# A change to a kernel

A Trainium2 kernel in raw Bass. Each change is traced through the code before it is run; then its result is given, and at the end why.

## The inputs

From the reference program:

~~~python
D_MODEL = 1024
BATCH = 1
SEQ = 512
DEPTH = 2
DEC_BATCH = 8
DEC_SEQ = 16
PAST_LEN = 128
CHUNK = 64
QBLOCK = 128
PLE_DIM = 256
H_RET = 8
DK_RET = D_MODEL // H_RET
DV_RET = 2 * DK_RET
RET_QK = H_RET * DK_RET
RET_V = H_RET * DV_RET
RET_IN = 2 * RET_QK + 2 * RET_V
H_SB = 16
HD_SB = D_MODEL // H_SB
D_FF = 2816
N_RET_LAYERS = (DEPTH + 1) // 2
N_SB_LAYERS = DEPTH // 2
ROPE_BASE = 10000.0
EPS = 1e-6
GN_EPS = 1e-5
kernel_name = 'retnet_stickbreaking_macaron_stream_step'
F32 = jnp.float32
_drawn_inputs = setup_inputs
def setup_inputs(seed: int = 0) -> dict:
    key = jax.random.key(seed)
    ks = jax.random.split(key, 24)
    def nrm(k, shape, scale):
        return jax.random.normal(k, shape, F32) * scale
    def gain(k, shape):
        return 1.0 + 0.02 * jax.random.normal(k, shape, F32)
    return {
        'x_prompt': nrm(ks[0], (BATCH, SEQ, D_MODEL), 1.0),
        'x_sample': nrm(ks[1], (DEC_BATCH, DEC_SEQ, D_MODEL), 1.0),
        'p_prompt': nrm(ks[2], (DEPTH, BATCH, SEQ, PLE_DIM), 1.0),
        'p_sample': nrm(ks[3], (DEPTH, DEC_BATCH, DEC_SEQ, PLE_DIM), 1.0),
        'state_ret': nrm(ks[4], (N_RET_LAYERS, DEC_BATCH, H_RET, DK_RET, DV_RET), 0.5),
        'cache_sb_k': nrm(ks[5], (N_SB_LAYERS, DEC_BATCH, PAST_LEN, H_SB, HD_SB), 1.0),
        'cache_sb_v': nrm(ks[6], (N_SB_LAYERS, DEC_BATCH, PAST_LEN, H_SB, HD_SB), 1.0),
        'norm_ffn_a': gain(ks[7], (DEPTH, D_MODEL)),
        'w_ffn_a_gu': nrm(ks[8], (DEPTH, D_MODEL, 2 * D_FF), D_MODEL ** -0.5),
        'w_ffn_a_down': nrm(ks[9], (DEPTH, D_FF, D_MODEL), D_FF ** -0.5),
        'norm_mix': gain(ks[10], (DEPTH, D_MODEL)),
        'ret_w_in': nrm(ks[11], (N_RET_LAYERS, D_MODEL, RET_IN), D_MODEL ** -0.5),
        'ret_w_out': nrm(ks[12], (N_RET_LAYERS, RET_V, D_MODEL), RET_V ** -0.5),
        'sb_w_qkv': nrm(ks[13], (N_SB_LAYERS, D_MODEL, 3 * H_SB * HD_SB), D_MODEL ** -0.5),
        'sb_w_out': nrm(ks[14], (N_SB_LAYERS, H_SB * HD_SB, D_MODEL), (H_SB * HD_SB) ** -0.5),
        'norm_ffn_b': gain(ks[15], (DEPTH, D_MODEL)),
        'w_ffn_b_gu': nrm(ks[16], (DEPTH, D_MODEL, 2 * D_FF), D_MODEL ** -0.5),
        'w_ffn_b_down': nrm(ks[17], (DEPTH, D_FF, D_MODEL), D_FF ** -0.5),
        'norm_ple': gain(ks[18], (DEPTH, D_MODEL)),
        'ple_w_gate': nrm(ks[19], (DEPTH, D_MODEL, D_MODEL), D_MODEL ** -0.5),
        'ple_w_proj': nrm(ks[20], (DEPTH, PLE_DIM, D_MODEL), PLE_DIM ** -0.5),
        'norm_final': gain(ks[21], (D_MODEL,)),
    }
def setup_inputs(seed=0):
    import zlib
    import numpy as np
    out = dict(_drawn_inputs(seed))
    spreads = {}
    factors = {'norm_ffn_a': 4.548,
     'norm_ffn_b': 6.433,
     'norm_ple': 64.0,
     'norm_final': 7.512,
     'cache_sb_k': 8.0,
     'cache_sb_v': 4.305}
    for name, (base, spread) in spreads.items():
        noise = np.random.default_rng([zlib.crc32(name.encode()), seed]).standard_normal(out[name].shape)
        drawn = base * np.exp(spread * noise) if base else spread * noise
        out[name] = __import__('jax').numpy.asarray(drawn.astype(out[name].dtype))
    for name, factor in factors.items():
        out[name] = (out[name] * factor).astype(out[name].dtype)
    return out
~~~

## The kernel

This version passes the check below. Parts that the changes do not touch are left out, as marked.

~~~python
import concourse.bass as bass
from concourse import mybir
from contextlib import ExitStack
P = 128
D = 1024
KT = D // P
SEQ, STREAMS, STEP = 512, 8, 16
TOK = SEQ + STREAMS * STEP
TT = TOK // P
HALF = TOK // 2
H_RET, DV = 8, 256
H_SB, HD = 16, 64
PAIRS = H_SB * HD // P
D_FF = 2816
PIECES = (8, 8, 6)
assert sum(PIECES) * P == D_FF
FFN_SLOTS = sum(2 * nf + KT for nf in PIECES)
RET_SLOTS, SB_SLOTS, PLE_SLOTS = 64, 32, 10
N_SLOTS = 4 * FFN_SLOTS + RET_SLOTS + SB_SLOTS + 2 * PLE_SLOTS
CREDIT = 4
EPS, GN_EPS = 1e-6, 1e-5
ZC = 1536
ZB = {(0, 0): (0, 0), (0, 1): (0, 512), (0, 3): (0, 896), (0, 2): (0, 1024), (1, 2): (0, 1280),
      (1, 0): (1, 0), (1, 1): (1, 512), (1, 3): (1, 896)}
ZW = [SEQ - P * _b for _b in range(4)]
Z_PAST, Z_NEW = 1024, 1280
RET_USES = []
# ... lines 28 to 31 left out
RET_USES += ["TO10", "TO11"] + [f"w{d}" for d in range(KT)]
def _sb_half_uses(r, a):
    out = [f"{n}{r}{h}" for n in "qkv" for h in "ab"]
    return out + [f"RA{a}", f"T{r}", f"RB{a}", f"AA{a}", f"AB{a}", f"ZA{r}", f"AS{a}", f"ZB{r}"]
def _w_uses(n):
    return [f"{n}{d}{h}" for d in range(KT) for h in "ab"]
SB_PRE = [f"{n}0{h}" for n in "qkv" for h in "ab"] + ["T0", "ZA0", "ZB0"]
SB_BODY = _sb_half_uses(1, 0) + _sb_half_uses(2, 1) + _w_uses("w")
SB_LAST = _sb_half_uses(1, 0) + _w_uses("y") + ["RA1", "RB1", "AA1", "AB1", "AS1"] + _w_uses("w")
SB_STEPS = H_SB // 4 - 1
def units(uses, use=None):
    upto = uses if use is None else uses[:uses.index(use) + 1]
    return sum(0 if u[0] in "ZR" else 2 if u[0] == "T" or u[:2] == "AS" else 1 for u in upto)
SB_FILLS = len(SB_PRE) + SB_STEPS * len(SB_BODY) + len(SB_LAST)
SB_UNITS = units(SB_PRE) + SB_STEPS * units(SB_BODY) + units(SB_LAST)
class At:
    def __init__(self, phases):
        self.of = []
        n = fill = unit = fed = g = ple = 0
        for i, ph in enumerate(phases):
            self.of.append(dict(i=i, kind=ph, n=n, fill=fill, unit=unit, fed=fed, g=g, ple=ple, norm=i,
                                ss=3 if ph == "sb" else unit % 4,
                                last=i == len(phases) - 1,
                                split_p=ph == "ffn" and phases[i + 1:i + 2] == ["ple"],
                                mixed=phases[i - 1] if i and phases[i - 1] in ("ret", "sb") else None))
            slots = {"ffn": FFN_SLOTS, "ret": RET_SLOTS, "sb": SB_SLOTS, "ple": PLE_SLOTS}[ph]
            fills = {"ffn": FFN_SLOTS, "ret": 4 * len(RET_USES), "sb": SB_FILLS, "ple": 16}[ph]
            units = {"ffn": FFN_SLOTS, "ret": 4 * len(RET_USES), "sb": SB_UNITS, "ple": 16}[ph]
            n, fill, unit, fed = n + slots, fill + fills, unit + units + 1, fed + KT
            g += sum(PIECES) * (ph == "ffn")
            ple += ph == "ple"
        self.n, self.fill, self.unit, self.fed = n, fill, unit, fed
def trunk(nc, phases, xT, pT, gains, wst, ones_d, ident_d, negtri_d, cs_d, dec_d, rmask_d, smask_d, gpow_d,
          bmask_d, bcap_d, st_d, kc_d, vc_d, y_o, stp_o, sts_o, k_o, v_o):
    F, R = mybir.dt.float32, mybir.dt.float32r
    ALU, ACT = mybir.AluOpType, mybir.ActivationFunctionType
# ... lines 68 to 71 left out
    with ctx:
        def sb(name, shape, dt=F, on=ctx):
            return on.enter_context(nc.sbuf_tensor(name, shape, dt))
# ... lines 75 to 132 left out
        ps = ctx.enter_context(nc.psum_tensor("ps", [P, 8, 512], F))
        def sem(name):
            return ctx.enter_context(nc.semaphore(name))
# ... lines 136 to 142 left out
        s_fill = sem("s_fill")
# ... lines 144 to 150 left out
        s_free = sem("s_free")
# ... lines 152 to 158 left out
        def apart(eng):
            eng.sem_inc(s_apart, 1)
        def halves(ap):
            return ap.rearrange("p (b c) -> p b c", b=2)
        def acc(u):
            return ps[:, 2 * u:2 * u + 2, 0:HALF]
        def flat(u):
            return ps[:, 2 * u:2 * u + 2, :].rearrange("p b c -> p (b c)")
        def zf(piece):
            return ps[:, 2 + 3 * piece:5 + 3 * piece, :].rearrange("p b c -> p (b c)")
        def by_stream(cols, s):
            return cols.rearrange("p (h s q) -> p h s q", h=2, s=STREAMS)[:, :, s, :]
        def landed(c, m, i=0, per=0):
            n = c["n"] + m
            return n % 4, 16 * (n // 4 + 1) + (4 * per) * i
        def slot_cols(kind, m):
            if kind == "ffn" and m >= FFN_SLOTS - KT:
                return PIECES[2] * P
            return D
        def next_cols(c, m):
            total = {"ffn": FFN_SLOTS, "ret": RET_SLOTS, "sb": SB_SLOTS, "ple": PLE_SLOTS}[c["kind"]]
            if m + 2 < total:
                return slot_cols(c["kind"], m + 2)
            return None if c["last"] else D
        def y_parts(what):
            top, bottom = slice(0, HD), slice(HD, P)
            return {"A": [(top, 0, slice(0, SEQ), slice(0, SEQ))],
                    "B": [(bottom, 1, slice(0, SEQ), slice(0, SEQ))],
                    "S": [(top, 0, slice(0, P), slice(SEQ, TOK)), (bottom, 0, slice(P, 2 * P), slice(SEQ, TOK))]}[what]
# ... lines 188 to 195 left out
            def load(c, m, i=0, per=0, cols=D):
                n = c["n"] + m + per * i
                r, _ = landed(c, m)
                sp.wait_ge(s_wlo, CREDIT + n - 3)
                sp.dma_start(raw[:, r, 0:cols], wst[n, :, 0:cols]).then_inc(s_raw[r], 16)
# ... lines 201 to 221 left out
        def _(pe):
            for s in (s_fill, s_ss, s_row):
                pe.sem_inc(s, CREDIT)
            def mm3(out, wh, wl, xh, xl, start, stop):
                for q, (a, b) in enumerate(((wh, xh), (wh, xl), (wl, xh))):
                    for h in range(2):
                        last = nc.tensor.matmul(out[:, h, :], a, b[:, HALF * h:HALF * (h + 1)],
                                                start=start and q == 0, stop=stop and q == 2,
                                                skip_group_check=True)
                return last
            def project(c, m, i, per, u, blocks, src_hi, src_lo, before=None):
                p = (c["n"] + m) % 2
                for b, (wb, xb) in enumerate(blocks):
                    if before is not None:
                        before(b)
                    last = mm3(acc(u), w_hi[:, p, wb * P:(wb + 1) * P], w_lo[:, p, wb * P:(wb + 1) * P],
                               src_hi[:, xb, :], src_lo[:, xb, :], b == 0, b == len(blocks) - 1)
                last.then_inc(s_fill, 1)
            def sum_squares(c):
                u = c["ss"]
                pe.wait_ge(s_ssum, CREDIT + c["fed"] + KT)
                for h in range(2):
                    last = nc.tensor.matmul(acc(u)[:, h, :], ones[:], ssum[:, HALF * h:HALF * (h + 1)],
                                            start=True, stop=True)
                last.then_inc(s_ss, 1)
            def fed(c):
                return lambda b: pe.wait_ge(s_xlo, CREDIT + c["fed"] + b + 1)
            def ffn(c):
                def step(m, i, per, first=False):
                    n, unit = c["n"] + m + per * i, c["unit"] + 1 + m + per * i
                    pe.wait_ge(s_wlo, CREDIT + n + 1)
                    pe.wait_ge(s_free, CREDIT + (unit - 3 if m > 2 or not first else c["unit"]))
                m = 0
                for nf_at, nf in enumerate(PIECES):
                    def body(i, m=m):
                        for j in range(4):
                            first = isinstance(i, int) and i == 0 and nf_at == 0
                            step(m + j, i, 4, first)
                            project(c, m + j, i, 4, (c["unit"] + 1 + m + j) % 4, [(k, k) for k in range(KT)],
                                    x_hi, x_lo, fed(c) if first and j == 0 else None)
                            if first and j == 1:
                                sum_squares(c)
# ... lines 264 to 271 left out
                    def ready(b, nf=nf, done=done):
                        if b == 0:
                            pe.wait_ge(s_glo, CREDIT + done - 1)
                        if b == nf - 1:
                            pe.wait_ge(s_glo, CREDIT + done)
# ... lines 277 to 315 left out
                            def last_y(b, d=d):
                                if d == 0 and b == 3:
                                    pe.wait_ge(s_ylo, CREDIT + 4 * i + 4)
# ... lines 319 to 379 left out
            def stick(c):
                pe.wait_ge(s_free, CREDIT + c["unit"])
                sum_squares(c)
                def logits(z, par, head, b, z0, start):
                    rows = slice(HD * head, HD * (head + 1))
                    w, end = (P, TOK) if b == 4 else (ZW[b], SEQ)
                    return nc.tensor.matmul(z[:, z0:z0 + w], bk[rows, par, b * P:(b + 1) * P],
                                            bq[rows, par, b * P:end], start=start, stop=False, skip_group_check=True)
                def run(uses, slots, frees, t):
                    for use in uses:
# ... lines 390 to 393 left out
                        if kind in "qkvwy":
# ... lines 395 to 401 left out
                            for n, (wb, xb) in enumerate(blocks):
                                if use == "q0a":
                                    pe.wait_ge(s_xlo, CREDIT + c["fed"] + n + 1)
                                wh, wl = w_hi[:, p, wb * P:(wb + 1) * P], w_lo[:, p, wb * P:(wb + 1) * P]
                                for q, (a, b) in enumerate(((wh, hi), (wh, lo), (wl, hi))):
# ... lines 407 to 412 left out
                        if kind == "T":
                            pe.wait_ge(s_free, CREDIT + frees + units(uses, f"v{r}b"))
                            for k in range(TT):
                                last = nc.tensor.transpose(f[:, k * P:(k + 1) * P], bvt[:, k * P:(k + 1) * P], ident[:])
# ... lines 417 to 421 left out
                        if kind == "Z":
                            pe.wait_ge(s_free, CREDIT + frees + units(uses, f"k{r}b"))
                            if piece == 0:
                                for n, b in enumerate((2, 0, 1, 3)):
# ... lines 426 to 476 left out
                whole = [(k, k) for k in range(KT)]
                def first_slots(kind, r):
                    return "qkv".index(kind), whole, "x"
                def body_slots(kind, r):
                    if kind == "w":
                        return 9 + r // 4, [(2 * (r % 4) + k, k) for k in range(2)], "y"
                    return 3 * r + "qkv".index(kind), whole, "x"
                def last_slots(kind, r):
                    if kind in "yw":
                        return 6 + "yw".index(kind), [(r, "yw".index(kind))], "y"
                    return 3 + "qkv".index(kind), whole, "x"
                frees = c["unit"] + 1
                run(SB_PRE, first_slots, frees, 0)
                frees += units(SB_PRE)
                with pe.Fori(0, SB_STEPS) as t:
                    run(SB_BODY, body_slots, frees + units(SB_BODY) * t, t)
                run(SB_LAST, last_slots, frees + units(SB_BODY) * SB_STEPS, SB_STEPS)
            pe.wait_ge(s_const, 48)
            for c in plan:
                {"ffn": ffn, "ret": ret, "sb": stick, "ple": ple}[c["kind"]](c)
            sum_squares(dict(ss=at.unit % 4, fed=at.fed))
        @block.scalar
        def _(act):
            for s in (s_whi, s_xhi, s_sq, s_root, s_silu, s_sig, s_gate, s_tri, s_ghi, s_phi, s_ohi, s_swap,
                      s_stp, s_sts, s_groot, s_yhi, s_soft, s_lhi, s_att):
                act.sem_inc(s, CREDIT)
            def split_hi(c, m, i, per, fill):
                cols = next_cols(c, m)
                if cols is None:
                    return
                r, value = landed(c, m + 2)
                act.wait_ge(s_raw[r], value + (4 * per) * i)
                act.wait_ge(s_fill, CREDIT + fill)
                nc.scalar.activation(w_hi[:, (c["n"] + m) % 2, 0:cols], raw[:, r, 0:cols], ACT.Copy).then_inc(s_whi, 1)
            def feed(c_fed, norm, d, s, value, hi=True):
                act.wait_ge(s, CREDIT + value)
                if hi:
                    nc.scalar.activation(x_hi[:, d, :], x[:, d, :], ACT.Copy,
                                         scale=gain[:, norm, d:d + 1]).then_inc(s_xhi, 1)
                act.wait_ge(s_ssum, CREDIT + c_fed + d - 1)
                nc.scalar.activation(sq[:, d % 2, :], x[:, d, :], ACT.Square).then_inc(s_sq, 1)
            def root(c):
                act.wait_ge(s_free, CREDIT + c["unit"] + 1)
                nc.scalar.activation(scr[:, 1, :], scr[:, 0, :], ACT.Sqrt).then_inc(s_root, 1)
            def ffn(c):
# ... lines 522 to 524 left out
                if c["mixed"] == "sb":
                    act.wait_ge(s_k_kept, CREDIT + PAIRS)
                    act.wait_ge(s_v_kept, CREDIT + PAIRS)
                m = 0
                o = c["unit"] + 1
# ... lines 530 to 593 left out
                    def fill(use):
                        return c["fill"] + uses.index(use) + n_u * i + 1
                    def free(use):
                        return o + uses.index(use) + n_u * i + 1
                    def to(hh):
                        for j in range(2):
                            act.wait_ge(s_free, CREDIT + free(f"TO{hh}{j}"))
                            nc.scalar.activation(y_hi[:, 2 * hh + j, :], scr[:, 2 + j, :], ACT.Copy).then_inc(s_yhi, 1)
# ... lines 602 to 639 left out
            def stick(c):
# ... lines 641 to 644 left out
                def soft(hh, pair, k, filled):
                    if k == 0:
                        act.wait_ge(s_fill, CREDIT + filled)
                        nc.scalar.activation(e[:, hh, :], zf(hh), ACT.Abs).then_inc(s_soft, 1)
                        return
                    act.wait_ge(s_soft, CREDIT + 6 * pair + 2 * (k - 1) + hh + 1)
                    if k == 1:
                        nc.scalar.activation(e[:, hh, :], e[:, hh, :], ACT.Exp, scale=-1.0).then_inc(s_soft, 1)
                    else:
                        nc.scalar.activation(e[:, hh, :], e[:, hh, :], ACT.Ln, bias=1.0).then_inc(s_soft, 1)
                def soft_rest(pair):
                    for k in (1, 2):
                        for hh in range(2):
                            soft(hh, pair, k, 0)
                def lhi(pair, hh):
                    act.wait_ge(s_sp, CREDIT + 2 * (2 * pair + hh) + 2)
                    nc.scalar.activation(l_hi[:, hh, :], e[:, hh, :], ACT.Copy).then_inc(s_lhi, 1)
                def att(pair, hh):
                    act.wait_ge(s_cap, CREDIT + 2 * pair + hh + 1)
                    nc.scalar.activation(e[:, hh, :], zf(hh), ACT.Exp).then_inc(s_att, 1)
                def yhi(what, a, filled):
                    act.wait_ge(s_fill, CREDIT + filled)
                    for rows, bank, src, dst in y_parts(what):
                        nc.scalar.activation(y_hi[rows, a, dst], ps[rows, bank, src], ACT.Copy).then_inc(s_ohi, 1)
                def section(uses, fills, slot, t, r, a):
                    def fill(use):
                        return fills + uses.index(use) + 1
                    split_hi(c, slot, t, 8, fill(f"q{r}b"))
                    lhi(2 * t + a, 0)
                    lhi(2 * t + a, 1)
                    split_hi(c, slot + 1, t, 8, fill(f"k{r}b"))
                    split_hi(c, slot + 2, t, 8, fill(f"v{r}b"))
                    att(2 * t + a, 0)
                    att(2 * t + a, 1)
                    yhi("A", a, fill(f"AA{a}"))
                    yhi("B", a, fill(f"AB{a}"))
                    soft(0, 2 * t + r, 0, fill(f"ZA{r}"))
                    yhi("S", a, fill(f"AS{a}"))
                    soft(1, 2 * t + r, 0, fill(f"ZB{r}"))
                    soft_rest(2 * t + r)
                fills = c["fill"]
                for m, name in enumerate("qkv"):
                    split_hi(c, m, 0, 0, fills + SB_PRE.index(f"{name}0b") + 1)
                soft(0, 0, 0, fills + SB_PRE.index("ZA0") + 1)
                soft(1, 0, 0, fills + SB_PRE.index("ZB0") + 1)
                soft_rest(0)
                fills += len(SB_PRE)
                with act.Fori(0, SB_STEPS) as t:
                    before = fills + len(SB_BODY) * t
                    section(SB_BODY, before, 3, t, 1, 0)
                    section(SB_BODY, before, 6, t, 2, 1)
                    split_hi(c, 9, t, 8, before + SB_BODY.index("w3b") + 1)
                    split_hi(c, 10, t, 8, before + SB_BODY.index("w7b") + 1)
                fills += len(SB_BODY) * SB_STEPS
                t = SB_STEPS
                section(SB_LAST, fills, 3, t, 1, 0)
                lhi(2 * t + 1, 0)
                lhi(2 * t + 1, 1)
                split_hi(c, 6 + 8 * t, 0, 0, fills + SB_LAST.index("y7b") + 1)
                att(2 * t + 1, 0)
                att(2 * t + 1, 1)
                for what in "ABS":
                    yhi(what, 1, fills + SB_LAST.index(f"A{what}1") + 1)
                frees = c["unit"] + 1 + SB_UNITS - units(SB_LAST)
                for d in range(KT):
                    feed(c["fed"] + KT, c["norm"] + 1, d, s_free, frees + units(SB_LAST, f"w{d}b"))
                split_hi(c, 7 + 8 * t, 0, 0, fills + SB_LAST.index("w7b") + 1)
            act.wait_ge(s_const, 48)
            for n in range(2):
                act.wait_ge(s_raw[n], 16)
                nc.scalar.activation(w_hi[:, n, :], raw[:, n, :], ACT.Copy).then_inc(s_whi, 1)
            for d in range(KT):
                act.wait_ge(s_x, 16 * KT)
# ... lines 718 to 722 left out
        def _(pool):
            for s in (s_ssum, s_rd, s_km, s_qm, s_stp_kept, s_k_kept, s_v_kept):
                pool.sem_inc(s, CREDIT)
            def add_squares(fed, norm):
                for d in range(KT):
                    pool.wait_ge(s_sq, CREDIT + fed + d + 1)
                    if d == 0:
                        pool.wait_ge(s_ss, CREDIT + norm)
                        nc.gpsimd.tensor_copy(ssum[:], sq[:, 0, :]).then_inc(s_ssum, 1)
                    else:
                        pool.wait_ge(s_ssum, CREDIT + fed + d)
                        nc.gpsimd.tensor_tensor(ssum[:], ssum[:], sq[:, d % 2, :], ALU.add).then_inc(s_ssum, 1)
            def ffn(c):
                if c["split_p"]:
                    pool.wait_ge(s_fill, CREDIT + c["fill"])
                    pool.dma_start(p_raw[:], pT[c["ple"]].rearrange("k p t -> p k t")).then_inc(s_p, 16)
            def ret(c):
# ... lines 740 to 748 left out
                nc.gpsimd.memset(qm[:], 0.0)
                pool.wait_ge(s_rstd, CREDIT + 5 * (c["norm"] + 1))
                def decay(h):
                    pool.wait_ge(s_dec, 16 * (h + 1))
                    nc.gpsimd.tensor_tensor(rd[:, 0, :], rd[:, 0, :], rstd[:], ALU.mult)
                    nc.gpsimd.tensor_tensor(rd[:, 1, :], rd[:, 1, :], rstd[:], ALU.mult).then_inc(s_rd, 1)
# ... lines 755 to 790 left out
            def stick(c):
# ... lines 792 to 796 left out
                def load(pair, par):
                    pool.dma_start(kc[:, par, :, :], kc_d[pair]).then_inc(s_kv[par], 16)
                    pool.dma_start(vc[:, par, :, :], vc_d[pair]).then_inc(s_kv[par], 16)
                def store(pair, par, k_free, v_free):
                    pool.wait_ge(s_free, CREDIT + k_free)
                    apart(pool)
                    pool.dma_start(k_o[pair], bk[:, par, :]).then_inc(s_k_out, 16)
                    pool.wait_ge(s_k_out, 16 * pair + 16)
                    pool.sem_inc(s_k_kept, 1)
                    pool.wait_ge(s_free, CREDIT + v_free)
                    apart(pool)
                    pool.dma_start(v_o[pair], bvt[:]).then_inc(s_v_out, 16)
                    pool.wait_ge(s_v_out, 16 * pair + 16)
                    pool.sem_inc(s_v_kept, 1)
                load(0, 0)
                load(1, 1)
                store(0, 0, o + units(SB_PRE, "k0b"), o + units(SB_PRE, "v0b"))
                o += units(SB_PRE)
                fills = c["fill"] + len(SB_PRE)
                with pool.Fori(0, SB_STEPS) as t:
                    for r, a in ((1, 0), (2, 1)):
                        store(2 * t + r, r % 2, o + units(SB_BODY, f"k{r}b") + units(SB_BODY) * t,
                              o + units(SB_BODY, f"v{r}b") + units(SB_BODY) * t)
                        pool.wait_ge(s_fill, CREDIT + fills + SB_BODY.index(f"AS{a}") + 1 + len(SB_BODY) * t)
                        apart(pool)
                        load(2 * t + a + 2, a)
                o += units(SB_BODY) * SB_STEPS
                store(PAIRS - 1, 1, o + units(SB_LAST, "k1b"), o + units(SB_LAST, "v1b"))
                pool.wait_ge(s_k_out, 16 * PAIRS)
                pool.wait_ge(s_v_out, 16 * PAIRS)
            add_squares(0, 0)
            for c in plan:
                {"ffn": ffn, "ret": ret, "sb": stick, "ple": lambda c: None}[c["kind"]](c)
                add_squares(c["fed"] + KT, c["norm"] + 1)
        @block.vector
        def _(dve):
# ... lines 833 to 835 left out
            tt, ts, stt = nc.vector.tensor_tensor, nc.vector.tensor_scalar, nc.vector.scalar_tensor_tensor
            def split_lo(c, m, i, per):
                cols = next_cols(c, m)
                if cols is None:
                    return
                n = c["n"] + m + 2 + per * i
                r, _ = landed(c, m + 2)
                p = (c["n"] + m) % 2
                dve.wait_ge(s_whi, CREDIT + n + 1)
                tt(w_lo[:, p, 0:cols], raw[:, r, 0:cols], w_hi[:, p, 0:cols].bitcast(F), ALU.subtract).then_inc(s_wlo, 1)
            def feed_lo(c_fed, norm, d):
                dve.wait_ge(s_xhi, CREDIT + c_fed + d + 1)
                stt(out=x_lo[:, d, :], in0=x[:, d, :], scalar=gain[:, norm, d:d + 1],
                    in1=x_hi[:, d, :].bitcast(F), op0=ALU.mult, op1=ALU.subtract).then_inc(s_xlo, 1)
            def one_over_rms(c, norm):
                u = c["ss"]
                dve.wait_ge(s_ss, CREDIT + norm + 1)
                ts(halves(scr[:, 0, :]), acc(u), 1.0 / D, EPS, ALU.mult, ALU.add).then_inc(s_free, 1)
                k = 5 * norm
                dve.wait_ge(s_root, CREDIT + norm + 1)
                nc.vector.reciprocal(scr[:, 2, :], scr[:, 1, :]).then_inc(s_rstd, 1)
                dve.wait_ge(s_rstd, CREDIT + k + 1)
# ... lines 858 to 860 left out
                dve.wait_ge(s_rstd, CREDIT + k + 3)
                ts(scr[:, 3, :], scr[:, 1, :], -0.5, 1.5, ALU.mult, ALU.add).then_inc(s_rstd, 1)
                dve.wait_ge(s_rstd, CREDIT + k + 4)
                tt(rstd[:], scr[:, 2, :], scr[:, 3, :], ALU.mult).then_inc(s_rstd, 1)
                dve.wait_ge(s_rstd, CREDIT + k + 5)
            def ffn(c):
                m = 0
                o = c["unit"] + 1
                for nf_at, nf in enumerate(PIECES):
# ... lines 870 to 903 left out
                    if nf_at == 0 and c["split_p"]:
                        dve.wait_ge(s_phi, CREDIT + c["ple"] + 1)
                        tt(p_lo[:], p_raw[:], p_hi[:].bitcast(F), ALU.subtract).then_inc(s_plo, 1)
                    def down(i, j, feed, m=m):
                        u = (o + m + j) % 4
                        d = 4 * i + j
                        dve.wait_ge(s_fill, CREDIT + c["fill"] + m + d + 1)
                        xd = halves(x[:, d, :])
                        stt(out=xd, in0=acc(u), scalar=0.5, in1=xd, op0=ALU.mult, op1=ALU.add).then_inc(s_free, 1)
                        split_lo(c, m + j, i, 4) if not isinstance(i, int) else split_lo(c, m + d, 0, 0)
                        if feed:
                            feed_lo(c["fed"] + KT, c["norm"] + 1, d)
# ... lines 916 to 948 left out
            def ret(c):
# ... lines 950 to 954 left out
                def body(i, last):
                    def u(use):
                        return (o + uses.index(use)) % 4
                    def fill(use):
                        return c["fill"] + uses.index(use) + n_u * i + 1
                    for hh in range(2):
# ... lines 961 to 975 left out
                        def to(ho):
                            for j in range(2):
                                use = f"TO{ho}{j}"
                                dve.wait_ge(s_fill, CREDIT + fill(use))
                                hcount = 2 * i + ho
                                dve.wait_ge(s_gate, CREDIT + 2 * hcount + j + 1)
                                dve.wait_ge(s_ylo, CREDIT + 2 * hcount + j - 1)
                                tt(scr[:, 2 + j, :], flat(u(use))[:, 0:TOK], sg[:, j, :], ALU.mult).then_inc(s_free, 1)
                                dve.wait_ge(s_yhi, CREDIT + 2 * hcount + j + 1)
                                tt(y_lo[:, 2 * ho + j, :], scr[:, 2 + j, :], y_hi[:, 2 * ho + j, :].bitcast(F),
                                   ALU.subtract).then_inc(s_ylo, 1)
# ... lines 987 to 998 left out
                        def by_token(j):
                            use = f"Tv{hh}{j}"
                            dve.wait_ge(s_fill, CREDIT + fill(use))
                            nc.vector.tensor_copy(vn[:, :, j * P:(j + 1) * P],
                                                  flat(u(use))[:, 0:TOK].rearrange("p (t c) -> p t c", t=TT)).then_inc(s_free, 1)
# ... lines 1004 to 1007 left out
                        def gate(j):
                            use = f"g{hh}{j}"
                            dve.wait_ge(s_fill, CREDIT + fill(use))
                            tt(halves(sg[:, j, :]), acc(u(use)), halves(rstd[:]), ALU.mult).then_inc(s_free, 1)
                            split_lo(c, 6 * hh + 4 + j, i, 16)
# ... lines 1013 to 1054 left out
                        for half in range(2):
                            use = f"SS{hh}{half}"
                            dve.wait_ge(s_fill, CREDIT + fill(use))
                            s4 = s0[:, 4 * half:4 * half + 4, :].rearrange("p s c -> p (s c)")
                            tt(s4, s4, flat(u(use)), ALU.add).then_inc(s_free, 1)
                    to(1)
                    for d in range(KT):
                        use = f"w{d}"
                        dve.wait_ge(s_fill, CREDIT + fill(use))
                        xd = halves(x[:, d, :])
                        tt(xd, xd, acc(u(use)), ALU.add).then_inc(s_free, 1)
                        if d % 2:
                            split_lo(c, 12 + d // 2, i, 16)
# ... lines 1068 to 1072 left out
            def stick(c):
                one_over_rms(c, c["norm"])
                dve.wait_ge(s_sb_in, 48)
                def masked(t, piece, table, op):
                    by_bank = t.rearrange("p (b c) -> p b c", b=3)
                    last_two = t[:, 768:ZC].rearrange("p (b c) -> p b c", b=2)[:, :, P:2 * P]
                    if piece == 0:
                        first = by_bank[:, :, 0:P]
                        tt(first, first, table[:, 0:1, :].to_broadcast([P, 3, P]), op)
                        return tt(last_two, last_two, table[:, 0:1, :].to_broadcast([P, 2, P]), op)
                    first, end = by_bank[:, 0:2, 0:P], t[:, Z_NEW + P:ZC]
                    tt(first, first, table[:, 0:1, :].to_broadcast([P, 2, P]), op)
                    tt(last_two, last_two, table[:], op)
                    return tt(end, end, table[:, 1, :], op)
                def softplus(piece, pair):
                    dve.wait_ge(s_soft, CREDIT + 6 * pair + 4 + piece + 1)
                    stt(out=e[:, piece, :], in0=zf(piece), scalar=0.0, in1=e[:, piece, :],
                        op0=ALU.max, op1=ALU.add).then_inc(s_sp, 1)
                    dve.wait_ge(s_sp, CREDIT + 2 * (2 * pair + piece) + 1)
                    masked(e[:, piece, :], piece, bmask, ALU.mult).then_inc(s_sp, 1)
                def llo(piece, pair):
                    dve.wait_ge(s_lhi, CREDIT + 2 * pair + piece + 1)
                    tt(l_lo[:, piece, :], e[:, piece, :], l_hi[:, piece, :].bitcast(F), ALU.subtract).then_inc(s_llo, 1)
                def cap(piece, filled):
                    dve.wait_ge(s_fill, CREDIT + filled)
                    masked(zf(piece), piece, bcap, ALU.min).then_inc(s_cap, 1)
                def ylo(what, pair, a):
                    for n, (rows, bank, src, dst) in enumerate(y_parts(what)):
                        dve.wait_ge(s_ohi, CREDIT + 4 * pair + "ABS".index(what) + n + 1)
                        op = tt(y_lo[rows, a, dst], ps[rows, bank, src], y_hi[rows, a, dst].bitcast(F), ALU.subtract)
                    op.then_inc(s_free, 2 if what == "S" else 1)
                def half(name, pair, par, h, filled):
                    cols = slice(HALF * h, HALF * (h + 1))
# ... lines 1106 to 1123 left out
                            dve.wait_ge(s_v_kept, CREDIT + pair)
                        tt(bvt[:, cols], ps[:, h, 0:HALF], rstd[:, cols], ALU.mult).then_inc(s_free, 1)
                def by_token(par, filled):
                    dve.wait_ge(s_fill, CREDIT + filled)
                    nc.vector.tensor_copy(bv[:, par, :, :].rearrange("p t c -> p (t c)"),
                                          flat(0)[:, 0:TOK]).then_inc(s_free, 2)
                def section(uses, fills, slot, t, r, a):
                    def fill(use):
                        return fills + uses.index(use) + 1
                    pr, pa, par = 2 * t + r, 2 * t + a, r % 2
                    half("q", pr, par, 0, fill(f"q{r}a"))
                    softplus(0, pa)
                    half("q", pr, par, 1, fill(f"q{r}b"))
                    split_lo(c, slot, t, 8)
                    softplus(1, pa)
                    half("k", pr, par, 0, fill(f"k{r}a"))
                    llo(0, pa)
                    half("k", pr, par, 1, fill(f"k{r}b"))
                    llo(1, pa)
                    split_lo(c, slot + 1, t, 8)
                    half("v", pr, par, 0, fill(f"v{r}a"))
                    half("v", pr, par, 1, fill(f"v{r}b"))
                    split_lo(c, slot + 2, t, 8)
                    cap(0, fill(f"RA{a}"))
                    by_token(par, fill(f"T{r}"))
                    cap(1, fill(f"RB{a}"))
                    for what in "ABS":
                        ylo(what, pa, a)
                def add(d, h, filled):
                    cols = slice(HALF * h, HALF * (h + 1))
                    dve.wait_ge(s_fill, CREDIT + filled)
                    tt(x[:, d, cols], x[:, d, cols], ps[:, h, 0:HALF], ALU.add).then_inc(s_free, 1)
                nc.vector.memset(bqs[0:HD, :, 1, :], 0.0)
                nc.vector.memset(bqs[HD:P, :, 0, :], 0.0)
# ... lines 1158 to 1160 left out
                        half(name, 0, 0, h, fills + SB_PRE.index(f"{name}0{'ab'[h]}") + 1)
                    split_lo(c, m, 0, 0)
                by_token(0, fills + SB_PRE.index("T0") + 1)
                fills += len(SB_PRE)
                with dve.Fori(0, SB_STEPS) as t:
                    before = fills + len(SB_BODY) * t
                    section(SB_BODY, before, 3, t, 1, 0)
                    section(SB_BODY, before, 6, t, 2, 1)
                    for d in range(KT):
                        for h in range(2):
                            add(d, h, before + SB_BODY.index(f"w{d}{'ab'[h]}") + 1)
                        if d % 4 == 3:
                            split_lo(c, 9 + d // 4, t, 8)
                fills += len(SB_BODY) * SB_STEPS
                t = SB_STEPS
                section(SB_LAST, fills, 3, t, 1, 0)
                for d in range(KT):
                    for h in range(2):
                        add(d, h, fills + SB_LAST.index(f"y{d}{'ab'[h]}") + 1)
                    if d in (3, 5):
                        softplus(d // 4, 2 * t + 1)
                for hh in range(2):
                    llo(hh, 2 * t + 1)
                split_lo(c, 6 + 8 * t, 0, 0)
                for hh in range(2):
                    cap(hh, fills + SB_LAST.index(f"R{'AB'[hh]}1") + 1)
                for what in "ABS":
                    ylo(what, 2 * t + 1, 1)
                for d in range(KT):
                    for h in range(2):
                        add(d, h, fills + SB_LAST.index(f"w{d}{'ab'[h]}") + 1)
                    feed_lo(c["fed"] + KT, c["norm"] + 1, d)
                split_lo(c, 7 + 8 * t, 0, 0)
            dve.wait_ge(s_const, 48)
            for n in range(2):
                dve.wait_ge(s_whi, CREDIT + n + 1)
                tt(w_lo[:, n, :], raw[:, n, :], w_hi[:, n, :].bitcast(F), ALU.subtract).then_inc(s_wlo, 1)
            for d in range(KT):
                feed_lo(0, 0, d)
# ... lines 1200 to 1207 left out
PHASES = ["ffn", "ret", "ffn", "ple", "ffn", "sb", "ffn", "ple"]
def _slots(w, np):
    k, n = w.shape[0] // P, w.shape[1] // P
    return w.reshape(k, P, n, P).transpose(2, 1, 0, 3)
def _stream(inputs, phases, np):
    out, ffn_at, ret_at, sb_at, ple_at = [], 0, 0, 0, 0
    def put(blocks):
        for b in blocks:
            b = b.reshape(P, -1)
            if b.shape[1] < D:
                b = np.concatenate([b, np.zeros((P, D - b.shape[1]), b.dtype)], 1)
            out.append(b)
    def w_out_part(w, i):
        s = _slots(w[4 * i * P:4 * (i + 1) * P], np)
        put(np.concatenate([s[2 * t], s[2 * t + 1]], 1) for t in range(KT // 2))
    for ph in phases:
# ... lines 1224 to 1241 left out
        elif ph == "sb":
            s = _slots(inputs["sb_w_qkv"][sb_at], np)
            w = _slots(inputs["sb_w_out"][sb_at], np)
            def qkv(p):
                put([s[p], s[8 + p], s[16 + p]])
            qkv(0)
            for t in range(SB_STEPS):
                qkv(2 * t + 1)
                qkv(2 * t + 2)
                put(np.concatenate([w[d][:, 2 * t:2 * t + 2] for d in range(4 * m, 4 * m + 4)], 1) for m in range(2))
            qkv(PAIRS - 1)
            put(np.concatenate([w[d][:, p:p + 1] for d in range(KT)], 1) for p in (PAIRS - 2, PAIRS - 1))
            sb_at += 1
        else:
            s = _slots(inputs["ple_w_proj"][ple_at], np)
            put(np.concatenate([s[4 * m + t] for t in range(4)], 1) for m in range(2))
            put(_slots(inputs["ple_w_gate"][ple_at], np))
            ple_at += 1
    return np.stack(out)
def _constants(np):
    f32 = np.float32
    pos = np.concatenate([np.arange(SEQ), np.tile(128 + np.arange(STEP), STREAMS)]).astype(f32)
    idx = np.concatenate([np.arange(SEQ), np.tile(np.arange(STEP), STREAMS)]).astype(np.float64)
# ... lines 1265 to 1284 left out
    def tokens(prompt, sample):
        t = np.concatenate([prompt.reshape(SEQ, -1), sample.reshape(TOK - SEQ, -1)])
        return t.T.reshape(-1, P, TOK)
# ... lines 1288 to 1299 left out
_ORDER = ["xT", "pT", "gains", "wst", "ones_d", "ident_d", "negtri_d", "cs_d", "dec_d", "rmask_d", "smask_d", "gpow_d",
          "bmask_d", "bcap_d", "st_d", "kc_d", "vc_d"]
_OUTS = [("y_o", (KT, P, TOK)), ("stp_o", (H_RET, P, DV)), ("sts_o", (H_RET, P, STREAMS, DV)),
         ("k_o", (PAIRS, P, TOK)), ("v_o", (PAIRS, P, TOK))]
def _program(nc, arrays, phases, mybir):
    args = [nc.dram_tensor(n, arrays[n].shape, mybir.dt.float32, kind="ExternalInput").ap() for n in _ORDER]
    args += [nc.dram_tensor(n, shape, mybir.dt.float32, kind="ExternalOutput").ap() for n, shape in _OUTS]
    trunk(nc, phases, *args)
# ... lines 1308 to 1317 left out
    def back(t, tail):
        t = t.reshape(D, TOK).T
        return (np.ascontiguousarray(t[:SEQ]).reshape((1, SEQ) + tail),
                np.ascontiguousarray(t[SEQ:]).reshape((STREAMS, STEP) + tail))
# ... lines 1322 to 1328 left out
~~~

## The check

Each version is built for the chip and then run in the instruction-level simulator with its race detector on. The run must end, and the outputs must be finite and agree with the reference within bounds. A version can fail by a data race, a semaphore race, a deadlock, NaN or inf, wrong values, a read of memory that it has not written, or a refusal by the build. The simulator fills memory that was never written with NaN and refuses most reads of bytes that still belong to an earlier tile.

## Change 1, to the kernel above

~~~diff
--- before.py
+++ after.py
@@ -37,13 +37,14 @@
     return [f"{n}{d}{h}" for d in range(KT) for h in "ab"]
 SB_PRE = [f"{n}0{h}" for n in "qkv" for h in "ab"] + ["T0", "ZA0", "ZB0"]
 SB_BODY = _sb_half_uses(1, 0) + _sb_half_uses(2, 1) + _w_uses("w")
-SB_LAST = _sb_half_uses(1, 0) + _w_uses("y") + ["RA1", "RB1", "AA1", "AB1", "AS1"] + _w_uses("w")
-SB_STEPS = H_SB // 4 - 1
+SB_MID = _sb_half_uses(1, 0) + _sb_half_uses(2, 1)
+SB_LAST = _sb_half_uses(1, 0) + _w_uses("w") + ["RA1", "RB1", "AA1", "AB1", "AS1"] + _w_uses("y")
+SB_STEPS = H_SB // 4 - 2
 def units(uses, use=None):
     upto = uses if use is None else uses[:uses.index(use) + 1]
     return sum(0 if u[0] in "ZR" else 2 if u[0] == "T" or u[:2] == "AS" else 1 for u in upto)
-SB_FILLS = len(SB_PRE) + SB_STEPS * len(SB_BODY) + len(SB_LAST)
-SB_UNITS = units(SB_PRE) + SB_STEPS * units(SB_BODY) + units(SB_LAST)
+SB_FILLS = len(SB_PRE) + SB_STEPS * len(SB_BODY) + len(SB_MID) + len(SB_LAST)
+SB_UNITS = units(SB_PRE) + SB_STEPS * units(SB_BODY) + units(SB_MID) + units(SB_LAST)
 class At:
     def __init__(self, phases):
         self.of = []
@@ -482,15 +483,18 @@
                         return 9 + r // 4, [(2 * (r % 4) + k, k) for k in range(2)], "y"
                     return 3 * r + "qkv".index(kind), whole, "x"
                 def last_slots(kind, r):
-                    if kind in "yw":
-                        return 6 + "yw".index(kind), [(r, "yw".index(kind))], "y"
-                    return 3 + "qkv".index(kind), whole, "x"
+                    if kind in "wy":
+                        first = 2 * "wy".index(kind)
+                        return 4 + first + r // 4, [(2 * (r % 4) + k, first + k) for k in range(2)], "y"
+                    return 1 + "qkv".index(kind), whole, "x"
                 frees = c["unit"] + 1
                 run(SB_PRE, first_slots, frees, 0)
                 frees += units(SB_PRE)
                 with pe.Fori(0, SB_STEPS) as t:
                     run(SB_BODY, body_slots, frees + units(SB_BODY) * t, t)
-                run(SB_LAST, last_slots, frees + units(SB_BODY) * SB_STEPS, SB_STEPS)
+                frees += units(SB_BODY) * SB_STEPS
+                run(SB_MID, body_slots, frees, SB_STEPS)
+                run(SB_LAST, last_slots, frees + units(SB_MID), SB_STEPS + 1)
             pe.wait_ge(s_const, 48)
             for c in plan:
                 {"ffn": ffn, "ret": ret, "sb": stick, "ple": ple}[c["kind"]](c)
@@ -666,7 +670,7 @@
                     act.wait_ge(s_fill, CREDIT + filled)
                     for rows, bank, src, dst in y_parts(what):
                         nc.scalar.activation(y_hi[rows, a, dst], ps[rows, bank, src], ACT.Copy).then_inc(s_ohi, 1)
-                def section(uses, fills, slot, t, r, a):
+                def section(uses, fills, slot, t, r, a, tile):
                     def fill(use):
                         return fills + uses.index(use) + 1
                     split_hi(c, slot, t, 8, fill(f"q{r}b"))
@@ -676,10 +680,10 @@
                     split_hi(c, slot + 2, t, 8, fill(f"v{r}b"))
                     att(2 * t + a, 0)
                     att(2 * t + a, 1)
-                    yhi("A", a, fill(f"AA{a}"))
-                    yhi("B", a, fill(f"AB{a}"))
+                    yhi("A", tile, fill(f"AA{a}"))
+                    yhi("B", tile, fill(f"AB{a}"))
                     soft(0, 2 * t + r, 0, fill(f"ZA{r}"))
-                    yhi("S", a, fill(f"AS{a}"))
+                    yhi("S", tile, fill(f"AS{a}"))
                     soft(1, 2 * t + r, 0, fill(f"ZB{r}"))
                     soft_rest(2 * t + r)
                 fills = c["fill"]
@@ -691,24 +695,29 @@
                 fills += len(SB_PRE)
                 with act.Fori(0, SB_STEPS) as t:
                     before = fills + len(SB_BODY) * t
-                    section(SB_BODY, before, 3, t, 1, 0)
-                    section(SB_BODY, before, 6, t, 2, 1)
+                    section(SB_BODY, before, 3, t, 1, 0, 0)
+                    section(SB_BODY, before, 6, t, 2, 1, 1)
                     split_hi(c, 9, t, 8, before + SB_BODY.index("w3b") + 1)
                     split_hi(c, 10, t, 8, before + SB_BODY.index("w7b") + 1)
                 fills += len(SB_BODY) * SB_STEPS
-                t = SB_STEPS
-                section(SB_LAST, fills, 3, t, 1, 0)
+                section(SB_MID, fills, 3, SB_STEPS, 1, 0, 0)
+                section(SB_MID, fills, 6, SB_STEPS, 2, 1, 1)
+                fills += len(SB_MID)
+                t = SB_STEPS + 1
+                section(SB_LAST, fills, 1, t, 1, 0, 2)
                 lhi(2 * t + 1, 0)
+                split_hi(c, 4 + 8 * t, 0, 0, fills + SB_LAST.index("w3b") + 1)
                 lhi(2 * t + 1, 1)
-                split_hi(c, 6 + 8 * t, 0, 0, fills + SB_LAST.index("y7b") + 1)
+                split_hi(c, 5 + 8 * t, 0, 0, fills + SB_LAST.index("w7b") + 1)
                 att(2 * t + 1, 0)
                 att(2 * t + 1, 1)
                 for what in "ABS":
-                    yhi(what, 1, fills + SB_LAST.index(f"A{what}1") + 1)
+                    yhi(what, 3, fills + SB_LAST.index(f"A{what}1") + 1)
                 frees = c["unit"] + 1 + SB_UNITS - units(SB_LAST)
                 for d in range(KT):
-                    feed(c["fed"] + KT, c["norm"] + 1, d, s_free, frees + units(SB_LAST, f"w{d}b"))
-                split_hi(c, 7 + 8 * t, 0, 0, fills + SB_LAST.index("w7b") + 1)
+                    feed(c["fed"] + KT, c["norm"] + 1, d, s_free, frees + units(SB_LAST, f"y{d}b"))
+                    if d % 4 == 3:
+                        split_hi(c, 6 + d // 4 + 8 * t, 0, 0, fills + SB_LAST.index(f"y{d}b") + 1)
             act.wait_ge(s_const, 48)
             for n in range(2):
                 act.wait_ge(s_raw[n], 16)
@@ -813,14 +822,17 @@
                 store(0, 0, o + units(SB_PRE, "k0b"), o + units(SB_PRE, "v0b"))
                 o += units(SB_PRE)
                 fills = c["fill"] + len(SB_PRE)
-                with pool.Fori(0, SB_STEPS) as t:
+                def step(uses, t):
                     for r, a in ((1, 0), (2, 1)):
-                        store(2 * t + r, r % 2, o + units(SB_BODY, f"k{r}b") + units(SB_BODY) * t,
-                              o + units(SB_BODY, f"v{r}b") + units(SB_BODY) * t)
-                        pool.wait_ge(s_fill, CREDIT + fills + SB_BODY.index(f"AS{a}") + 1 + len(SB_BODY) * t)
+                        store(2 * t + r, r % 2, o + units(uses, f"k{r}b") + units(SB_BODY) * t,
+                              o + units(uses, f"v{r}b") + units(SB_BODY) * t)
+                        pool.wait_ge(s_fill, CREDIT + fills + uses.index(f"AS{a}") + 1 + len(SB_BODY) * t)
                         apart(pool)
                         load(2 * t + a + 2, a)
-                o += units(SB_BODY) * SB_STEPS
+                with pool.Fori(0, SB_STEPS) as t:
+                    step(SB_BODY, t)
+                step(SB_MID, SB_STEPS)
+                o += units(SB_BODY) * SB_STEPS + units(SB_MID)
                 store(PAIRS - 1, 1, o + units(SB_LAST, "k1b"), o + units(SB_LAST, "v1b"))
                 pool.wait_ge(s_k_out, 16 * PAIRS)
                 pool.wait_ge(s_v_out, 16 * PAIRS)
@@ -1127,7 +1139,7 @@
                     dve.wait_ge(s_fill, CREDIT + filled)
                     nc.vector.tensor_copy(bv[:, par, :, :].rearrange("p t c -> p (t c)"),
                                           flat(0)[:, 0:TOK]).then_inc(s_free, 2)
-                def section(uses, fills, slot, t, r, a):
+                def section(uses, fills, slot, t, r, a, tile):
                     def fill(use):
                         return fills + uses.index(use) + 1
                     pr, pa, par = 2 * t + r, 2 * t + a, r % 2
@@ -1148,7 +1160,7 @@
                     by_token(par, fill(f"T{r}"))
                     cap(1, fill(f"RB{a}"))
                     for what in "ABS":
-                        ylo(what, pa, a)
+                        ylo(what, pa, tile)
                 def add(d, h, filled):
                     cols = slice(HALF * h, HALF * (h + 1))
                     dve.wait_ge(s_fill, CREDIT + filled)
@@ -1164,33 +1176,40 @@
                 fills += len(SB_PRE)
                 with dve.Fori(0, SB_STEPS) as t:
                     before = fills + len(SB_BODY) * t
-                    section(SB_BODY, before, 3, t, 1, 0)
-                    section(SB_BODY, before, 6, t, 2, 1)
+                    section(SB_BODY, before, 3, t, 1, 0, 0)
+                    section(SB_BODY, before, 6, t, 2, 1, 1)
                     for d in range(KT):
                         for h in range(2):
                             add(d, h, before + SB_BODY.index(f"w{d}{'ab'[h]}") + 1)
                         if d % 4 == 3:
                             split_lo(c, 9 + d // 4, t, 8)
                 fills += len(SB_BODY) * SB_STEPS
-                t = SB_STEPS
-                section(SB_LAST, fills, 3, t, 1, 0)
+                section(SB_MID, fills, 3, SB_STEPS, 1, 0, 0)
+                section(SB_MID, fills, 6, SB_STEPS, 2, 1, 1)
+                fills += len(SB_MID)
+                t = SB_STEPS + 1
+                section(SB_LAST, fills, 1, t, 1, 0, 2)
+                for d in range(KT):
+                    for h in range(2):
+                        add(d, h, fills + SB_LAST.index(f"w{d}{'ab'[h]}") + 1)
+                    if d in (3, 4):
+                        softplus(d - 3, 2 * t + 1)
+                    if d in (5, 6):
+                        llo(d - 5, 2 * t + 1)
+                    if d % 4 == 3:
+                        split_lo(c, 4 + d // 4 + 8 * t, 0, 0)
+                for piece in range(2):
+                    cap(piece, fills + SB_LAST.index(f"R{'AB'[piece]}1") + 1)
+                for what in "ABS":
+                    ylo(what, 2 * t + 1, 3)
                 for d in range(KT):
                     for h in range(2):
                         add(d, h, fills + SB_LAST.index(f"y{d}{'ab'[h]}") + 1)
-                    if d in (3, 5):
-                        softplus(d // 4, 2 * t + 1)
-                for hh in range(2):
-                    llo(hh, 2 * t + 1)
-                split_lo(c, 6 + 8 * t, 0, 0)
-                for hh in range(2):
-                    cap(hh, fills + SB_LAST.index(f"R{'AB'[hh]}1") + 1)
-                for what in "ABS":
-                    ylo(what, 2 * t + 1, 1)
-                for d in range(KT):
-                    for h in range(2):
-                        add(d, h, fills + SB_LAST.index(f"w{d}{'ab'[h]}") + 1)
-                    feed_lo(c["fed"] + KT, c["norm"] + 1, d)
-                split_lo(c, 7 + 8 * t, 0, 0)
+                    if d:
+                        feed_lo(c["fed"] + KT, c["norm"] + 1, d - 1)
+                    if d % 4 == 3:
+                        split_lo(c, 6 + d // 4 + 8 * t, 0, 0)
+                feed_lo(c["fed"] + KT, c["norm"] + 1, KT - 1)
             dve.wait_ge(s_const, 48)
             for n in range(2):
                 dve.wait_ge(s_whi, CREDIT + n + 1)
@@ -1245,12 +1264,16 @@
             def qkv(p):
                 put([s[p], s[8 + p], s[16 + p]])
             qkv(0)
-            for t in range(SB_STEPS):
+            def w_out(p):
+                put(np.concatenate([w[d][:, p:p + 2] for d in range(4 * m, 4 * m + 4)], 1) for m in range(2))
+            for t in range(PAIRS // 2 - 1):
                 qkv(2 * t + 1)
                 qkv(2 * t + 2)
-                put(np.concatenate([w[d][:, 2 * t:2 * t + 2] for d in range(4 * m, 4 * m + 4)], 1) for m in range(2))
+                if t < SB_STEPS:
+                    w_out(2 * t)
             qkv(PAIRS - 1)
-            put(np.concatenate([w[d][:, p:p + 1] for d in range(KT)], 1) for p in (PAIRS - 2, PAIRS - 1))
+            w_out(PAIRS - 4)
+            w_out(PAIRS - 2)
             sb_at += 1
         else:
             s = _slots(inputs["ple_w_proj"][ple_at], np)
~~~

### Trace

1. Hunks in order.
 - Constants: SB_MID (a body without w fills); SB_LAST swaps its w and y blocks; SB_STEPS goes from 3 to 2; fill and unit totals change.
 - PE: `last_slots` gets new slots, two blocks per fill and y tiles 0 to 3; SB_MID is run at t=2 and SB_LAST at t=3.
 - ACT: `section` takes `tile` for y_hi; the tail interleaves lhi, split_hi and feed.
 - Pool: `step(uses, t)` is called in the loop and once for SB_MID.
 - DVE: `ylo` writes `tile`; the tail reorders add, softplus, llo, cap, feed_lo and split_lo.
 - `_stream`: `w_out(p)` packs weights for two pairs.

2. Do the slots still total SB_SLOTS = 32? PRE uses 0-2 and the two bodies 3-18. MID at t=2 has 3+16=19..21 and 6+16=22..24. LAST at t=3 has 1+24=25..27 for qkv, 28 and 29 for w, 30 and 31 for y. The stream puts qkv(0), {1,2,w(0)}, {3,4,w(2)}, {5,6}, 7, w(4), w(6): 3+8+8+6+3+2+2=32. `if t < SB_STEPS` drops the w slots only for t=2. The orders agree.

3. Does each weight block meet its y tile? `w_out(4)` concatenates `w[d][:, 4:6]` over four d, so block 2*(d%4)+k is pair 4+k. PE w reads `first + k` = tiles 0,1. MID section a=0 is pair 2*2+0=4 to tile 0; a=1 is pair 5 to tile 1. LAST section is pair 6 to tile 2, and the tail is pair 7 to tile 3. PE y reads tiles 2,3 with `w_out(6)`. The products match the reference sum, grouped differently.

4. Do tiles 2 and 3 exist in y_hi and y_lo? `ret` writes `y_hi[:, 2 * hh + j, :]` and `y_lo[:, 2 * ho + j, :]` with indices up to 3, under the same names. Bounds are met. Whether a stick buffer shares those bytes lies in the omitted allocation lines (75-132); no printed line shows such an alias.

5. WAR on y tiles. MID rewrites tiles 0,1 after the body's w fills. ACT passed `split_hi(c, 10, ...)` on w7b of t=1, and DVE passed the add of w7b, before their MID writes. Tiles 2,3 have no earlier stick reader. LAST's w fills read 0,1 while ACT and DVE may only write 3. That is safer than reusing tile 1.

6. RAW on y tiles. In LAST, w0a follows AS0 and two zero-unit Z fills; y0a follows AS1. The wait for kinds "qkvwy" is in left-out lines. The uses alternate halves with AS counting 2 and freed at once by `2 if what == "S"`, so any count covering the bank's previous user also covers the ylo writes. A wait bound to the name w0a cannot be excluded, but nothing printed shows one.

7. Unit and fill totals. SB_BODY minus 16 w fills is SB_MID, so SB_UNITS and SB_FILLS each shrink by 16. `At` adds the new totals, and unit % 4 for the following ffn is unchanged. LAST has the same count as before. ACT's `frees = c["unit"] + 1 + SB_UNITS - units(SB_LAST)` equals PE's frees + units(SB_MID).

8. Landing counts in split_hi. MID slot 3, i=2, per=8 waits `value + 32*2`; sixteen slots are four laps of four, or 64. LAST slot 1, i=3 gives +96 for 24 slots, six laps. Exact. s_whi order on ACT: LAST section fills slots 27,28,29; then m=28,29,30,31 fill 30,31,32,33. DVE waits in the same order. `next_cols` at m=30 and 31 gives D because sb is not last in PHASES.

9. Are weights overwritten while in use? Slots 28 and 29 end at w3b and w7b; split_hi m=28 and m=29 wait on exactly those. Slots 30 and 31 end at y3b and y7b; d=3 and d=7 wait on those. Closed.

10. Deadlock in the LAST w block. ACT: lhi(7,0), split_hi 28, lhi(7,1), split_hi 29. lhi(7,0) needs softplus(0,7), which DVE issues after add w3 and before split_lo 28. PE reaches w3b with slot 28 ready from the section's split_lo(slot+1). ACT then splits slot 30, so DVE's split_lo at d=3 proceeds. w4 uses slot 29, loaded from the section's last split. Softplus(1,7) follows add w4, ACT does lhi(7,1); llo(0) at d=5 and llo(1) at d=6 find s_lhi. At d=7 DVE waits for slot 31, which ACT splits after w7b. There is no cycle.

11. The softplus inputs for pair 7: `s_soft` 6*7+5 and +6 come from ACT's `soft_rest(7)` ending the section. Does l_hi still feed RA0/RB0 when lhi(7,0) writes? ACT already waited on fills AA0 and AS0, which follow RA0 and RB0 in PE order. l_lo is rewritten after DVE's ylo waits for the same fills. Both closed.

12. Tail after w7b: PE RA1 and RB1 follow, DVE caps, ACT att and yhi, DVE ylo with pair 7. s_ohi reaches 4*7+4; MID contributed four per pair, so the count is gapless.

13. Feeding. ACT feed(d) waits s_free at y{d}b, after both adds of x[:, d]. DVE runs feed_lo(d-1) after add d. At d=3 DVE waits slot 32's whi, which ACT gives after feed(3) and y3b. feed(3) needs s_ssum from Pool, whose last stores need only k1b and v1b frees and no later DVE work. x_hi's last stick readers are LAST's qkv, already freed. The final feed_lo(7) follows the loop, giving eight. No cycle.

14. Pool at MID: stores 5 and 6 and loads 6 and 7, with waits o + units(SB_MID, ...) + 2*units(SB_BODY) and fills + index + 1 + 2*len(SB_BODY). `o` is advanced only after both calls. The last store is pair 7 with the right base. s_k_out reaches 16*8 and each kept count increases by one per pair.

15. New operands: each is an existing tile at a different index; partition starts 0 and 64 are as before. Two blocks per fill in LAST have the form the body already uses. The SP loader's loops are left out; the slot total is unchanged.

16. Weighing: slots, blocks, counts and waits close in every printed place. The riskiest access is the y0a read of y_hi and y_lo tiles 2,3, backed by ret's index range and the two-unit AS release from `op.then_inc(s_free, 2 if what == "S" else 1)`. Remaining risk is an unseen alias or a named wait on PE. The forecast is a pass.

Verdict before the run: it passes the check (chance of passing: 83 in 100).

### Result

The version passed the check.

## Why change 1 passed

A near version deadlocked:

~~~text
DeadlockException: Deadlock detected!
simulate(): machine quiescent with 18 timeline(s) still parked — deadlock:
  core 0 I-13642: parked on SemWait { wait: SyncWait { sync_type: semaphore, id: 159, ant_name: Some("s_sp"), wait_mode: sem_ge_imm, wait_value: Some(36), wait_reg: None }, receive_overhead_ns: 8 }
  core 0 I-14600: parked on SemWait { wait: SyncWait { sync_type: semaphore, id: 126, ant_name: Some("s_sq"), wait_mode: sem_ge_imm, wait_value: Some(53), wait_reg: None }, receive_overhead_ns: 8 }
[cut]
~~~

From that version to this one:

~~~diff
--- before.py
+++ after.py
@@ -707,6 +707,6 @@
                 section(SB_LAST, fills, 1, t, 1, 0, 2)
                 lhi(2 * t + 1, 0)
+                split_hi(c, 4 + 8 * t, 0, 0, fills + SB_LAST.index("w3b") + 1)
                 lhi(2 * t + 1, 1)
-                split_hi(c, 4 + 8 * t, 0, 0, fills + SB_LAST.index("w3b") + 1)
                 split_hi(c, 5 + 8 * t, 0, 0, fills + SB_LAST.index("w7b") + 1)
                 att(2 * t + 1, 0)
~~~

The order of waits in the LAST tail could break most easily. DVE's w loop runs `softplus(d - 3, 2 * t + 1)` at d=3, then `split_lo(c, 4 + d // 4 + 8 * t, 0, 0)`. The second softplus of pair 7 comes only at d=4. That split_lo waits on `s_whi`, which ACT raises in `split_hi(c, 4 + 8 * t, ...)`.

Here ACT issues this split between the two lhi calls. Apart from its landed weights it needs only the fill w3b, so DVE gets past d=3 and reaches the softplus that `lhi(2 * t + 1, 1)` awaits.

The near version had both lhi calls first. `lhi` waits for `CREDIT + 2 * (2 * pair + hh) + 2`; for pair 7 and hh 1 that is 4 + 30 + 2 = 36, the printed `s_sp` value. DVE stood in split_lo waiting for ACT, and ACT in lhi waiting for DVE.

The `s_sq` wait for 53 fits Pool's `add_squares` after the stick phase: 4 + 48 + 0 + 1. It is a follower, since feed comes later on ACT. DVE's own wait is not in the printed part of the message. Its place is read from the code: ACT has passed `lhi` for hh 0, so DVE has issued the first softplus, and the split_lo after it needs a split that ACT has not reached. The deciding rule, that each engine meets its waits in program order, comes from the code's per-engine order, and the message agrees.

On a chip. No chip run of this version is shown, and a pass in the simulator leaves that open.

The trace in hindsight. The forecast was right. Step 10 decided it: it places lhi(7,0), split_hi 28, lhi(7,1) against DVE's softplus and split_lo and finds no cycle, which is exactly the order that the near version lacked.

Step 11 is false in "DVE's ylo waits for the same fills": ylo waits on `s_ohi`. The fill wait is in ACT's yhi, which raises `s_ohi` after it, so the ordering still holds through ACT.

Steps 4 and 6 rested on left-out lines, the allocations and PE's wait for kinds "qkvwy". The pass settles both doubts for the simulator: no alias and no name-bound wait made this version fail.

To carry over. When a tail that alternates between two engines is reordered, list each engine's waits in program order and check that no weight split needed by the other engine stands behind a wait for that engine's later work.
